# A change to a kernel

A Trainium2 kernel in raw Bass for eight cores. Each change is traced through the code before it is run; then its result is given, and at the end why.

## The inputs

From the reference program:

~~~python
D_MODEL = 1024
BATCH = 1
SEQ = 512
DEPTH = 1
GDN_HEADS = 4
GDN_DK = 64
GDN_DV = 64
GDN_CONV = 4
GDN_CHUNK = 64
MOBA_HEADS = 4
MOBA_HD = 64
MOBA_BLOCK = 256
MOBA_TOPK = 3
MOBA_QCHUNK = 32
MLA_HEADS = 4
MLA_Q_LORA = 192
MLA_KV_LORA = 128
MLA_NOPE = 64
MLA_ROPE = 32
MLA_V = 64
MLA_QBLOCK = 128
ROPE_THETA = 10000.0
S5_GROUP = 16
S5_GROUPS = 16
S5_WIDTH = S5_GROUP * S5_GROUPS
S5_STATE = 64
D_FF = 2816
FFN_CONV = 3
EPS = 1e-6
GDN_W = GDN_HEADS * GDN_DV
MOBA_W = MOBA_HEADS * MOBA_HD
MLA_W = MLA_HEADS * MLA_V
D_MIX = GDN_W + MOBA_W + MLA_W + S5_WIDTH
SPLITS = (GDN_HEADS * GDN_DK, GDN_HEADS * GDN_DK, GDN_W, GDN_W, GDN_HEADS, GDN_HEADS,
          MOBA_W, MOBA_W, MOBA_W,
          MLA_Q_LORA, MLA_KV_LORA, MLA_ROPE,
          S5_WIDTH)
N_IN = sum(SPLITS)
kernel_name = 'hymba_style_hybrid_trunk'
~~~

The reference program's inputs, by name, type and shape, before any split over the cores:

~~~text
x: float32 [1, 512, 1024]
norm1_g: float32 [1, 1024]
w_in: float32 [1, 1024, 2408]
gdn_conv_w: float32 [1, 4, 768]
gdn_a_log: float32 [1, 4]
gdn_dt_bias: float32 [1, 4]
gdn_norm_g: float32 [1, 64]
mla_q_norm_g: float32 [1, 192]
mla_w_uq: float32 [1, 192, 384]
mla_kv_norm_g: float32 [1, 128]
mla_w_ukv: float32 [1, 128, 512]
s5_lam_re: float32 [1, 16, 64]
s5_lam_im: float32 [1, 16, 64]
s5_b_re: float32 [1, 16, 64, 16]
s5_b_im: float32 [1, 16, 64, 16]
s5_c_re: float32 [1, 16, 16, 64]
s5_c_im: float32 [1, 16, 16, 64]
s5_d: float32 [1, 16, 16]
s5_log_dt: float32 [1, 16]
s5_glu_w: float32 [1, 256, 256]
s5_glu_b: float32 [1, 256]
w_out: float32 [1, 1024, 1024]
norm2_g: float32 [1, 1024]
ffn_w_up: float32 [1, 1024, 5632]
ffn_conv_w: float32 [1, 3, 5632]
ffn_w_down: float32 [1, 2816, 1024]
final_norm_g: float32 [1024]
~~~

## The kernel

This version passes the check below. Parts that the changes do not touch are left out, as marked.

~~~python
import math
from contextlib import ExitStack
import numpy as np
import concourse.bass as bass
from concourse import mybir
F32 = mybir.dt.float32
BF16 = mybir.dt.bfloat16
ALU = mybir.AluOpType
ACT = mybir.ActivationFunctionType
AX = mybir.AxisListType
CORES = 8
RING = 3
STRIP = 64
P = 128
L = 512
OWN = L // CORES
HALO = 2
WIN = OWN + HALO
W0 = L - WIN
PAD = WIN
D = 1024
KD = D // P
H = 4
HD = 64
PAIRS = H // 2
CH = 64
NCH = L // CH
QC = 2
QT = QC * CH
CONV = 4
QW = QT + CONV
LEVELS = 6
QLORA, KVLORA, ROPE, MLA_QK = 192, 128, 32, 96
G, GW, NS = 16, 16, 64
ST = G * NS // P
PROBS = 3
BLK = 4
DFF = 2816
JF = DFF // P
UPG = JF // 2
EPS = 1e-6
BIG = 1e30
ROUND = 1.5 * 2.0 ** 23
TWO_PI = (6.28125, 1.9350051879882812e-3, 3.0199159819567529e-7)
A_Q, A_K, A_V, A_Z, A_A, A_B, M_Q, M_K, M_V, C_Q, C_KV, C_KR, S_U = (
    0, 256, 512, 768, 1024, 1028, 1032, 1288, 1544, 1800, 1992, 2120, 2152)
MIX_ORDER = [6, 7, 2, 3, 4, 5, 0, 1]
EARLY = (["mvA"], ["bt"], ["lt0", "lt1"])
FILL = ["mvB", "lt2", "lt3", "uA", "uB", "z 0", "mk0", "z 1", "mk1", "su", "cq", "horner 0", "bu 0",
        "css", "zm", "bu 1", "kvss", "cqn 0", "scan 0", "mlaq", "mlak0", "mlak1", "y 0", "gelu 0",
        "mlavA", "mlavB", "glu 0", "glu 1", "score 0", "score 1", "diag 0", "score 2", "diag 1"]
LEAD = 0
PACE = (0.0, 0.114, 0.339, 0.424, 0.552, 0.625, 0.714, 0.803, 1.0)
CONSTS = [("ident", P), ("zeros", HALO), ("istack", CH), ("blockones", P), ("dmask", CH), ("level", LEVELS * CH),
# ... lines 55 to 59 left out
    _at += _w
CONST_COLS = _at
VECS = [("n1", KD), ("n2", KD), ("conv", CONV * 6), ("qn", 2), ("kvn", 1), ("glub", 2), ("sd", 2), ("gn", 1), ("lre", ST),
        ("lim", ST), ("ldt", ST), ("dtb", 1), ("alog", 1), ("taps", 3 * 2 * JF), ("b", 2 * ST * GW), ("c", 2 * ST * GW)]
VO, _at = {}, 0
for _n, _w in VECS:
    VO[_n] = _at
    _at += _w
VEC_COLS = _at
UNIT = 4 * D
IN_UNITS = 6
U_TOK, U_LATE = 2, 5
U_OUT0 = IN_UNITS
U_FFN0 = U_OUT0 + 2
DPU = 4
DOWNS = -(-JF // DPU)
FFN_ORDER = [("up", 0), ("up", 1)]
for _n in range(DOWNS):
    FFN_ORDER += [("up", _g) for _g in (2 * _n + 2, 2 * _n + 3) if _g < UPG] + [("down", _n)]
UNITS = U_FFN0 + len(FFN_ORDER)
PIECE = 1024
WARM = 3
WUQ, WUKV, WGLU = 2 * D, 3 * D, 3 * D + 512
def constants(core):
    c = np.zeros((P, CONST_COLS), np.float32)
    def put(name, a):
        c[:a.shape[0], CO[name]:CO[name] + a.shape[1]] = a
    r = np.arange(P)
# ... lines 88 to 109 left out
    put("ropec", np.tile(np.concatenate([cos, cos]), (4, 1)))
    put("ropes", np.tile(np.concatenate([-sin, sin]), (4, 1)))
# ... lines 112 to 116 left out
def vectors(a):
    v = np.zeros((P, VEC_COLS), np.float32)
    def put(name, arr, row=0, col=0):
        v[row:row + arr.shape[0], VO[name] + col:VO[name] + col + arr.shape[1]] = arr
    put("n1", a["norm1_g"][0].reshape(KD, P).T)
# ... lines 122 to 128 left out
    put("gn", np.tile(a["gdn_norm_g"][0][:, None], (2, 1)))
    put("lre", a["s5_lam_re"][0].reshape(ST, P).T)
    put("lim", a["s5_lam_im"][0].reshape(ST, P).T)
    put("ldt", np.repeat(a["s5_log_dt"][0].reshape(ST, 2).T, NS, axis=0))
    put("dtb", a["gdn_dt_bias"][0][:, None], row=64)
    put("alog", a["gdn_a_log"][0][:, None])
    put("taps", a["ffn_conv_w"][0].reshape(3 * 2 * JF, P).T)
    for r, name in enumerate(("s5_b_re", "s5_b_im")):
        b = a[name][0].reshape(ST, 2, NS, GW).transpose(1, 2, 0, 3).reshape(P, ST * GW)
# ... lines 138 to 144 left out
    def cols(at, n, width=P):
        t = np.zeros((KD, P, width), np.float32)
        t[:, :, :n] = w_in[:, at:at + n].reshape(KD, P, n)
        return t.transpose(1, 0, 2).reshape(P, KD * width)
    misc = np.zeros((KD, P, P), np.float32)
    for at, col, n in ((0, C_KR, 32), (32, C_KR + 16, 16), (48, C_KR, 16), (64, A_A, 4), (96, A_B, 4)):
        misc[:, :, at:at + n] = w_in[:, col:col + n].reshape(KD, P, n)
    misc = misc.transpose(1, 0, 2).reshape(P, D)
# ... lines 153 to 179 left out
_INS = ["x", "norm1_g", "w_in", "gdn_conv_w", "gdn_a_log", "gdn_dt_bias", "gdn_norm_g", "mla_q_norm_g",
# ... lines 181 to 183 left out
def hybrid_core(nc, a):
    ctx = ExitStack()
    with ctx:
        def sb(name, shape, dt=F32):
            return ctx.enter_context(nc.sbuf_tensor(name, shape, dt))
        def sem(name):
            return ctx.enter_context(nc.semaphore(name))
        def sems(name):
            return [sem(f"{name}{p}") for p in range(PAIRS)]
# ... lines 193 to 197 left out
        fixed = sb("fixed", [P, 3])
        n1 = sb("n1", [P, KD])
        ones = sb("ones", [P, P])
        ident16 = sb("ident16", [WIN, WIN], BF16)
        mask16 = sb("mask16", [WIN, L], BF16)
        misc = sb("misc", [P, L])
        rows = sb("rows", [P, L])
        tok = sb("tok", [P, NCH, 4, 2])
        aneg = sb("aneg", [P, 1])
# ... lines 207 to 211 left out
        GDN = 4 * 2 * L + 3 * L + 2 * 2 * QT
# ... lines 213 to 217 left out
        mov = sb("mov", [P, BLK, 256])
        utok = sb("utok", [P, BLK, 256])
        ckv = sb("ckv", [P, L])
# ... lines 221 to 228 left out
        BC = 2 * ST * 2 * GW
# ... lines 230 to 254 left out
        def frame(k, first=0, n=L):
            return hT[:, k, PAD + first:PAD + first + n]
        blocks_of, stack_of = [], []
        for p in range(PAIRS):
# ... lines 259 to 265 left out
            BLOCKED = at
# ... lines 267 to 276 left out
            stack_of.append(s)
        k0_raw = stack_of[0]["U"].rearrange("p c i -> p (c i)")
        rA, rB = (mov[0:4].rearrange("p b n -> p (b n)")[:, L * n:L * n + L] for n in range(2))
        rC, rD = (utok[0:4].rearrange("p b n -> p (b n)")[:, L * n:L * n + L] for n in range(2))
        squares = s5buf[:, 0:KD * L].rearrange("p (k t) -> p k t", k=KD)
        power = s5buf[:, 0:S5T].rearrange("p (r s t) -> p r s t", r=2, s=ST)
        tmp = s5buf[:, S5T:S5T + 4 * ST * WIN]
# ... lines 284 to 300 left out
        FFN_SLOTS = [S_S5, S_S5BUF, U_LATE % RING, S_GDN, S_GDN + 1, S_GDN + 2, S_FRAME, U_OUT0 % RING,
                     (U_OUT0 + 1) % RING]
        ps = ctx.enter_context(nc.psum_tensor("ps", [P, 8 * L], F32))
        def bank(b, n=L, at=0):
            return ps[:, b * L + at:b * L + at + n]
        both_parts = ps[:, 4 * L:8 * L].rearrange("p (h q c a i) -> p h q c a i", h=2, q=PAIRS, c=NCH // 2, a=2)
        beta_k = utok[:].rearrange("p b n -> p (b n)").rearrange("p (c a i) -> p c a i", c=NCH, a=2)
        YT = ps[0:CH, 2 * L:4 * L].rearrange("p (c n) -> p c n", c=NCH)
        WB = ps[:, 2 * L:4 * L]
        s_x = [sem(f"frame_loaded{k}") for k in range(KD)]
        s_const, s_vec, s_win, s_gain, s_store = (sem(n) for n in (
            "constants_loaded", "vectors_loaded", "window_loaded", "gain_loaded", "stored"))
# ... lines 313 to 315 left out
        side_done, side_used = ({n: sem(f"{n}_{what}") for n in ("qss", "tok")} for what in ("in_psum", "used"))
# ... lines 317 to 323 left out
        conv0, silu_done, row_act, row_dve = (sem(n) for n in (
            "conv_first_tap", "silu_done", "rows_by_scalar", "rows_by_vector"))
# ... lines 326 to 329 left out
        K_NORMED, DECAY_ARG, BETA_K, LT_DONE, KW_KD_DONE, ATT_DONE, BETA_V = range(1, 8)
        K_SUMS, GAMMA, BETA, KK, KQ, V_TOKENS = range(1, 7)
        K_SQUARES, K_FACTOR, G_LAST, G_EXP, K_HALF, K_BLOCKS, DECAY = range(1, 8)
        U_W, W_T, TRANSITIONS, W_STATE, O_PS, O_T = range(1, 7)
        U_DONE, W_DONE, WT_DONE, PT_DONE, O_SQUARES, O_FACTOR = range(1, 7)
        V_NEW, O_SUMS, O_HALF, O_NORMED, MIXED = range(1, 6)
        qd_ready, vbd_ready, m1_ps, m1_ready, x_ready, yt_ps, invT_ready, m2_ps, kv_ps, state_ready = (sems(n) for n in (
            "qd_blocks", "v_blocks", "m1_ps", "m1_ready", "inverse", "inverse_transposed", "inverse_blocks", "m2_ps",
            "state_ps", "state_ready"))
        z_ready = sem("z_silu_ready")
# ... lines 340 to 357 left out
        x3_sq, x3_sum, x3_fac, y_ready = (sem(n) for n in ("x3_squares", "x3_sums", "x3_factor", "out_ready"))
        def C(name, w=None, lo=0, hi=P, off=0):
            return const[lo:hi, CO[name] + off:CO[name] + off + (w or dict(CONSTS)[name])]
        def V(name, col=0, n=1, lo=0, hi=P):
            return vec[lo:hi, VO[name] + col:VO[name] + col + n]
        ident, istack = C("ident"), C("istack")
        S = lambda k: s5p[:, k, :]
        def blocks(t, c):
            return t[:, c].rearrange("p a i -> p (a i)")
        def flat(t):
            return t.rearrange("p c i -> p (c i)")
        def half(t, e):
            return t[HD * e:HD * e + HD]
        def ps3(b, n=NCH, at=0):
            return bank(b, n * CH, at).rearrange("p (c i) -> p c i", c=n)
        PARTS = {n: 8 for n in ("misc", "k0", "v0", "k1", "v1", "ckv", "mk0", "mk1", "mvA", "mvB", "uA", "uB")}
        PARTS.update(q=2, su=2, zm=4, cq=2)
        SUB = {"misc": (0, 0), "k0": (0, 1), "v0": (0, 2), "k1": (0, 3), "v1": (1, 0), "q": (1, 1), "ckv": (1, 3),
               "mk0": (3, 0), "mk1": (3, 1), "su": (3, 2), "zm": (4, 0), "cq": (5, 0)}
        SILU = ["k0", "v0", "q", "k1", "v1"]
        SIDE = {"qss": 2, "tok": 3}
        def done(name):
            return (side_done[name], 1) if name in SIDE else (tile_done, TN[name] + 1)
        def used(name):
            return (side_used[name], 1) if name in SIDE else (tile_used[TN[name] % 2], TN[name] // 2 + 1)
        def tile_bank(name):
            return SIDE[name] if name in SIDE else TN[name] % 2
        slot_of = [u % RING if u < U_FFN0 else FFN_SLOTS[(u - U_FFN0) % len(FFN_SLOTS)] for u in range(UNITS)]
        turn = [slot_of[:u + 1].count(slot_of[u]) for u in range(UNITS)]
        def pieces_of(u):
            if u < U_FFN0:
                return [(piece, UNIT // len(slots[slot_of[u]]) * i) for i, piece in enumerate(slots[slot_of[u]])]
            n = UNIT if u < UNITS - 1 else D * (JF - DPU * (DOWNS - 1))
            return [(weights_at(u, at, PIECE), at) for at in range(0, n, PIECE)]
        def loaded(u):
            return slot_loaded[slot_of[u]], 16 * sum(len(pieces_of(v)) for v in range(u + 1) if slot_of[v] == slot_of[u])
        def slot(u):
            return slots[slot_of[u]][0]
        def weights_at(u, at, n):
            pieces = slots[slot_of[u]]
            piece, at = divmod(at, UNIT // len(pieces))
            return pieces[piece][:, at:at + n]
        def tile(name):
            return [("proj", (name, i)) for i in range(PARTS.get(name, 1))] + [("evac", name)]
        def steps(plan):
            out = []
            for name in plan:
                out += [(name.split()[0], int(name.split()[1]))] if " " in name else tile(name)
            return out
        def chain(p):
            levels = [(s, (p, l)) for l in range(1, LEVELS) for s in ("m1", "m2")]
            return ([("gkk", p), ("gkq", p), ("gv", p), ("m1", (p, 0))] + levels + [("yt", p), ("guw", p), ("gpt", p)]
                    + [("rec", (p, c)) for c in range(NCH - 1)] + [("gws", p), ("gfin", p), ("gout", p), ("gfac", p), ("gouT", p)])
        def woven(main, fill):
            out, n = [], 0
            for m, step in enumerate(main):
                out.append(step)
                part, rest = divmod((m + 1) / len(main) * (len(PACE) - 1), 1)
                part = int(part)
                share = PACE[part] + rest * (PACE[min(part + 1, len(PACE) - 1)] - PACE[part])
                upto = round(len(fill) * share)
                out += fill[n:upto]
                n = upto
            return out
        def side_by_side(first, second):
            out = []
            for m in range(max(len(first), len(second))):
                out += first[m:m + 1] + second[m:m + 1]
            return out
        ORDER = [("rms", 0)] + tile("misc")[:8] + [("s5coef", 0), ("rmssum", 0), ("evac", "misc"), ("norm", 0)]
        ORDER += tile("k0") + tile("v0") + [("s5tab", 0)] + tile("q")
        ORDER += [("silu", "k0"), ("silu", "v0"), ("silu", "q")] + tile("k1") + tile("v1")[:8]
        ORDER += [("rows", 0), ("gnorm", 0)] + tile("qss")[:1] + tile("ckv")[:4] + [("evac", "v1"), ("rows", 1)]
        ORDER += tile("ckv")[4:8] + tile("tok") + [("gates", 0), ("evac", "qss"), ("evac", "ckv")]
        c0, c1 = chain(0), chain(1)
        ORDER += [c0[0], ("silu", "k1"), ("silu", "v1")] + steps(EARLY[0]) + [c0[1]] + steps(EARLY[1])
        ORDER += [c0[2], ("gnorm", 1)] + steps(EARLY[2]) + [c0[3], ("gates", 1)]
        fill = steps(FILL)
        for u in range(2 * H):
# ... lines 437 to 450 left out
        OUTS = [arg for step, arg in ORDER if step == "out"]
        TILES = [arg for step, arg in ORDER if step == "evac" and arg not in SIDE]
        TN = {n: i for i, n in enumerate(TILES)}
        UNIT_FREE = {0: [done("k1")], 1: [done("ckv")], 2: [done("uB")], 3: [done("su")], 4: [done("zm")],
# ... lines 455 to 459 left out
        def slot_free(u):
            if turn[u] > 1:
                return UNIT_FREE[max(v for v in range(u) if slot_of[v] == slot_of[u])]
            first = {S_FRAME: [(pv_done, 2 * H)], S_S5: [(y_ps, 1)], S_S5BUF: [(y_ps, 1)]}
            first.update({S_GDN + n: [(late_dve[p], MIXED) for p in range(PAIRS)] for n in range(3)})
            return first.get(slot_of[u], [])
        def head_of(u):
            return u // H, u % H
        SCALE = (HD ** -0.5, MLA_QK ** -0.5)
# ... lines 469 to 471 left out
        for step, arg in ORDER:
# ... lines 473 to 515 left out
        def _(pe):
            def mm(out, lhsT, rhs, start=True, stop=True):
                return pe.matmul(out, lhsT, rhs, start=start, stop=stop)
            def strips(out, lhsT, rhs, start=True, stop=True):
                for at in range(0, lhsT.shape[-1], STRIP):
                    ins = mm(out[at:at + STRIP], lhsT[:, at:at + STRIP], rhs, start, stop)
                return ins
            def weights_of(name):
                if name in ("misc", "k0", "v0"):
                    pe.wait_ge(first_loaded[SUB[name][1]], 16)
                elif name in SUB:
                    pe.wait_ge(*loaded(SUB[name][0]))
                elif name in ("mvA", "mvB", "uA", "uB"):
                    pe.wait_ge(*loaded(U_TOK))
            def project(name, i):
# ... lines 531 to 559 left out
                    pe.wait_ge(qsq, 1)
                    ins = mm(bank(b, PAIRS * QT), C("blockones"), gqs[:].rearrange("p a t -> p (a t)"))
                elif name == "tok":
                    pe.wait_ge(row_act, 6)
                    pe.wait_ge(row_dve, 3)
                    for c in range(NCH):
                        for e in range(2):
                            ins = mm(ps[64 * e:64 * e + 64, b * L + 8 * c:b * L + 8 * c + 8],
# ... lines 568 to 583 left out
                elif name == "kvss":
                    pe.wait_ge(*used("ckv"))
                    ins = mm(bank(b), ones[:], kvs[:])
                elif name == "mlaq":
# ... lines 588 to 604 left out
            def inverse_transposed(p, l, key):
                s = stack_of[p]
                pe.wait_ge(x_ready[p], l + 1)
                if wide_free[key]:
                    pe.wait_ge(*wide_free[key])
                for c in range(NCH):
                    ins = pe.transpose(YT[:, c, :], s["X"][:, c], ident)
                ins.then_inc(yt_ps[p], 1)
            def col(p, c, w=CH, at=0):
                return bank(4 + p, w, at + w * c)
            mixed = {6: (s5mix, 1), 7: (s5mix, 2), 0: (late_dve[0], MIXED), 1: (late_dve[1], MIXED)}
            mixed.update({2 + pr: (attmix, pr + 1) for pr in range(4)})
            for step, arg in ORDER:
# ... lines 618 to 622 left out
                elif step == "rmssum":
                    pe.wait_ge(sq_added, KD - 1)
                    mm(bank(7), ones[:], squares[:, 0]).then_inc(rms_ps, 1)
                elif step == "proj":
                    project(*arg)
                elif step == "gnorm":
                    p = arg
                    pe.wait_ge(s_const, 16)
                    pe.wait_ge(pre_act[p], K_SQUARES)
                    mm(bank(4 + p), C("blockones"), flat(stack_of[p]["U"])).then_inc(pre_ps[p], 1)
                elif step == "gates":
                    p = arg
                    pe.wait_ge(row_dve, 3)
                    mm(bank(6 + p), C("selbc", P, lo=0, hi=4, off=P * p), rows[0:4, :]).then_inc(pre_ps[p], 1)
                    pe.wait_ge(pre_act[p], K_FACTOR)
                    mm(bank(4 + p), C("selbc", P, lo=32, hi=36, off=P * p), rows[32:36, :]).then_inc(pre_ps[p], 1)
                elif step == "gkk":
                    p = arg
                    b, s = blocks_of[p], stack_of[p]
# ... lines 642 to 664 left out
                        ins = strips(col(p, c), blocks(blocks_of[p]["V"], c), istack)
# ... lines 666 to 853 left out
            def up_group(g, u):
                pe.wait_ge(*loaded(u))
                if g == 1:
                    pe.wait_ge(row_diag, 1)
                    mm(bank(6, WIN), ones[0:WIN], diag[:, 0]).then_inc(row_ps, 1)
                if g >= 2:
                    pe.wait_ge(up_scaled, g - 1)
                for m in range(4):
                    for k in range(KD):
                        ins = strips(bank(4 + g % 2, WIN, WIN * m), weights_at(u, L * k + P * m, P), h2T[:, k],
                                     k == 0, k == KD - 1)
                ins.then_inc(up_done, 1)
            def halves(lhsT, rhs, start, stop):
                for hf in range(2):
                    ins = mm(bank(0)[OWN * hf:OWN * hf + OWN], lhsT, rhs[hf], start, stop)
                return ins
            def down_part(n, u):
                pe.wait_ge(*loaded(u))
                if n == 0:
                    halves(C("ident", OWN, hi=WIN, off=HALO), [x2[:, L * hf:L * hf + L] for hf in range(2)], True, False)
                for j in range(DPU * n, min(DPU * n + DPU, JF)):
                    if j % 2 == 0:
                        pe.wait_ge(g_ready, j // 2 + 1)
                    ins = halves(g_all[:, j], [weights_at(u, D * (j % DPU) + L * hf, L) for hf in range(2)], False,
                                 j == JF - 1)
                ins.then_inc(down_done, 1)
# ... lines 880 to 886 left out
        def _(act):
            chain_n = [0]
            def link(ins):
                chain_n[0] += 1
                ins.then_inc(act_step, 1)
                act.wait_ge(act_step, chain_n[0])
            def use_ln_exp():
                act.preload_act_table_set("natural_log_exp_and_others")
            use_ln_exp()
            act.wait_ge(cleared, 5)
            def inverse_blocks(p):
                for e in range(2):
                    act.activation(half(blocks_of[p]["Y"], e)[:, :, e, :], YT[:, :, CH * e:CH * e + CH],
                                   ACT.Copy).then_inc(invT_ready[p], 1)
            conv_n, mask_done = 0, False
            for step, arg in ORDER:
                if step == "s5coef":
                    act.wait_ge(s_vec, 16)
                    act.activation(S(2), V("ldt", n=ST), ACT.Exp).then_inc(s5_act, 1)
                    act.wait_ge(s5_dve, 1)
                    act.activation(S(9), S(3), ACT.Exp).then_inc(s5_act, 1)
                elif step == "rms":
                    for k in range(KD):
                        act.wait_ge(s_x[k], 16)
                        act.activation(squares[:, k], frame(k), ACT.Square).then_inc(sq_ready, 1)
                elif step == "rmssum":
                    act.wait_ge(rms_ps, 1)
                    link(act.activation(rstd[:], bank(7), ACT.Ln, scale=1.0 / D, bias=fixed[:, 0:1]))
                    act.activation(rstd[:], rstd[:], ACT.Exp, scale=-0.5).then_inc(rstd_ready, 1)
                    act.wait_ge(s_const, 16)
                    act.activation(ident16[:], C("ident", WIN, hi=WIN), ACT.Copy).then_inc(masks16, 1)
                    act.activation(mask16[:], C("mask", hi=WIN), ACT.Copy).then_inc(masks16, 1)
                elif step == "s5tab":
                    act.wait_ge(rms_ps, 1)
                    for s in range(ST):
                        ins = act.activation(power[:, 1, s], C("steps"), ACT.Exp, scale=s5p[:, 3, s:s + 1])
                    ins.then_inc(mag_ready, 1)
                    act.wait_ge(s5_dve, 2)
                    act.activation(S(7), S(6), ACT.Sin).then_inc(s5_act, 1)
                    act.activation(S(8), S(16), ACT.Sin).then_inc(s5_act, 1)
                elif step == "evac":
                    name = arg
                    b = tile_bank(name)
# ... lines 930 to 934 left out
                    if name == "k0":
                        act.wait_ge(*used(name))
                        act.activation(gk[0], k0_raw, ACT.Copy, scale=V("conv", 6 * 3 + 2)).then_inc(conv0, 1)
                    elif name in ("v0", "k1", "v1"):
                        p, j = int(name[1]), "qkv".index(name[0])
                        act.activation((gk if j == 1 else gv)[p], bank(b), ACT.Copy,
                                       scale=V("conv", 6 * 3 + 2 * j + p)).then_inc(conv0, 1)
                    elif name == "q":
                        for p in range(PAIRS):
                            act.activation(gq[:, p], bank(b, QT, QW * p + CONV), ACT.Copy,
                                           scale=V("conv", 6 * 3 + p)).then_inc(conv0, 1)
                    elif name == "qss":
                        act.wait_ge(*done(name))
                        link(act.activation(gqs[:].rearrange("p a t -> p (a t)"), bank(b, PAIRS * QT), ACT.Ln,
                                            bias=fixed[:, 0:1]))
                        act.activation(gqs[:].rearrange("p a t -> p (a t)"), gqs[:].rearrange("p a t -> p (a t)"), ACT.Exp,
                                       scale=-0.5, bias=fixed[:, 1:2]).then_inc(free, 1)
                    elif name == "bt":
                        act.activation(bt.rearrange("p r f n -> p (r f n)"), bank(b), ACT.Copy).then_inc(free, 1)
                    elif name[:2] == "lt":
                        r, s0 = divmod(4 * int(name[2]), ST)
                        act.activation(power[:, r, s0:s0 + 4].rearrange("p s n -> p (s n)"), bank(b), ACT.Copy).then_inc(free, 1)
                    elif name in ("mvA", "mvB"):
                        if name == "mvA":
                            act.wait_ge(row_dve, 3)
                        m = 2 * (name == "mvB")
                        act.activation(mov[:, m:m + 2].rearrange("p m n -> p (m n)"), bank(b), ACT.Copy).then_inc(free, 1)
                    elif name in ("uA", "uB"):
                        act.wait_ge(pre_ps[PAIRS - 1], KK)
# ... lines 964 to 982 left out
                    elif name == "css":
                        act.activation(cqs[:, 0], bank(b, WIN), ACT.Ln, scale=1.0 / QLORA, bias=fixed[:, 0:1]).then_inc(free, 1)
                        act.wait_ge(*used(name))
                        act.activation(cqs[:, 0], cqs[:, 0], ACT.Exp, scale=-0.5).then_inc(cq_fac, 1)
                    elif name == "kvss":
                        act.activation(kvs[:], bank(b), ACT.Ln, scale=1.0 / KVLORA, bias=fixed[:, 0:1]).then_inc(free, 1)
                        act.wait_ge(*used(name))
                        act.activation(kvs[:], kvs[:], ACT.Exp, scale=-0.5).then_inc(kv_fac, 1)
                    elif name == "mlaq":
                        for h in range(H):
# ... lines 993 to 1014 left out
                        act.activation(gqs[:].rearrange("p a t -> p (a t)"), t, ACT.Square).then_inc(qsq, 1)
                elif step == "rows" and arg == 0:
                    act.wait_ge(*used("misc"))
                    act.activation(rA, misc[64:68, :], ACT.Identity, bias=V("dtb", lo=64, hi=68)).then_inc(row_act, 1)
                    act.activation(rC, misc[96:100, :], ACT.Tanh, scale=0.5).then_inc(row_act, 1)
                    act.wait_ge(row_act, 1)
                    link(act.activation(rB, rA, ACT.Abs))
                    use_ln_exp()
                    act.activation(aneg[0:4], V("alog", hi=4), ACT.Exp).then_inc(row_act, 1)
                    link(act.activation(rB, rB, ACT.Exp, scale=-1.0))
                    act.activation(rB, rB, ACT.Ln, bias=fixed[0:4, 2:3]).then_inc(row_act, 1)
                elif step == "rows":
                    act.wait_ge(row_dve, 2)
                    act.activation(rB, rows[0:4, :], ACT.Exp).then_inc(row_act, 1)
                    act.activation(rows[96:100, :], rD, ACT.Exp).then_inc(row_act, 1)
                elif step == "gnorm":
                    p = arg
                    t = flat(stack_of[p]["U"])
                    if p:
                        use_ln_exp()
                    act.wait_ge(silu_done, SILU.index(f"k{p}") + 1)
                    act.activation(t, gk[p], ACT.Square).then_inc(pre_act[p], 1)
                    act.wait_ge(pre_ps[p], K_SUMS)
                    link(act.activation(t, bank(4 + p), ACT.Ln, bias=fixed[:, 0:1]))
                    act.activation(t, t, ACT.Exp, scale=-0.5).then_inc(pre_act[p], 1)
                elif step == "gates":
                    p = arg
                    b, s = blocks_of[p], stack_of[p]
                    act.wait_ge(pre_ps[p], GAMMA)
                    act.activation(glast[p][:], ps3(6 + p)[:, :, CH - 1], ACT.Exp).then_inc(pre_act[p], 1)
                    act.activation(expg[p][:], bank(6 + p, QT, L - QT), ACT.Exp).then_inc(pre_act[p], 1)
                    act.wait_ge(pre_dve[p], K_NORMED)
                    act.wait_ge(blocks_clear, 2)
# ... lines 1048 to 1050 left out
                    act.wait_ge(pre_dve[p], DECAY_ARG)
                    act.activation(flat(s["DT"]), flat(s["DT"]), ACT.Exp).then_inc(pre_act[p], 1)
                elif step in ("m1", "yt"):
                    p, l = (arg, LEVELS) if step == "yt" else arg
# ... lines 1055 to 1057 left out
                elif step == "guw":
                    p = arg
                    act.wait_ge(late_ps[p], U_W)
                    act.activation(flat(stack_of[p]["U"]), bank(4 + p), ACT.Copy).then_inc(late_act[p], 1)
                    act.activation(blocks_of[p]["W"].rearrange("p c a i -> p (c a i)"), WB, ACT.Copy,
                                   scale=-1.0).then_inc(late_act[p], 1)
# ... lines 1064 to 1127 left out
            def tile_of(g, m):
                return m // 2 * JF + 2 * g + m % 2
# ... lines 1130 to 1135 left out
                                   scale=V("taps", 2 * 2 * JF + tile_of(g, m))).then_inc(up_tap, 1)
# ... lines 1137 to 1145 left out
        def _(dve):
            chain_n = [0]
            def link(ins):
                chain_n[0] += 1
                ins.then_inc(dve_step, 1)
                dve.wait_ge(dve_step, chain_n[0])
            def taps(dst, b, at, col, name):
                for tap, back in ((2, 1), (1, 2), (0, 3)):
                    n = dst.shape[1]
                    skip = max(0, back - at)
                    src = k0_raw[:, 0:n - skip] if name == "k0" else bank(b, n - skip, at + skip - back)
                    ins = dve.scalar_tensor_tensor(dst[:, skip:], src,
                                                   V("conv", 6 * tap + col), dst[:, skip:], ALU.mult, ALU.add)
                    if back < 3:
                        link(ins)
                return ins
            def tokc(q, p, e=None):
                v = tok[:] if e is None else tok[64 * e:64 * e + 64]
                return v[:, :, q, p:p + 1].broadcast_to([P if e is None else 64, NCH, CH])
            conv_n = 0
            for step, arg in ORDER:
                if step == "s5coef":
                    dve.wait_ge(s_vec, 16)
                    dve.tensor_scalar(S(0), V("lre", n=ST), -1e-4, None, ALU.min)
                    link(dve.tensor_copy(S(1), V("lim", n=ST)))
# ... lines 1171 to 1180 left out
                    link(dve.scalar_tensor_tensor(S(16), S(6), -1.0, S(6), ALU.mult, ALU.max))
                    dve.tensor_scalar(S(16), S(16), -1.0, math.pi / 2, ALU.mult, ALU.add).then_inc(s5_dve, 1)
                    link(dve.tensor_tensor(S(12), S(0), S(0), ALU.mult))
                    link(dve.tensor_tensor(S(13), S(1), S(1), ALU.mult))
                    link(dve.tensor_tensor(S(12), S(12), S(13), ALU.add))
                    link(dve.reciprocal(S(13), S(12)))
                elif step == "rms":
                    dve.wait_ge(s_n1, 16)
                    for k in range(KD):
                        dve.wait_ge(sq_ready, k + 1)
                        dve.tensor_scalar(frame(k), frame(k), n1[:, k:k + 1], None, ALU.mult).then_inc(gained, 1)
                        if k > 1:
                            dve.wait_ge(sq_added, k - 1)
                        if k:
                            dve.tensor_tensor(squares[:, 0], squares[:, 0], squares[:, k], ALU.add).then_inc(sq_added, 1)
                elif step == "norm":
                    for k in range(KD):
                        if k < KD - 1:
                            dve.wait_ge(raw_used, k + 1)
                        else:
                            dve.wait_ge(*done("k0"))
                        dve.tensor_tensor(frame(k), frame(k), rstd[:], ALU.mult).then_inc(h_ready, 1)
                elif step == "s5tab":
                    dve.wait_ge(s5_act, 4)
                    link(dve.tensor_tensor(S(10), S(9), S(8), ALU.mult))
                    link(dve.tensor_tensor(S(11), S(9), S(7), ALU.mult))
# ... lines 1207 to 1223 left out
                    link(dve.tensor_tensor(bbar[:, 1], bbar[:, 1], bbar[:, 2], ALU.add))
                    dve.wait_ge(s_const, 16)
                    for r in range(2):
                        for g in range(2):
                            ins = dve.tensor_scalar(bbd[:, r, :, g, :], bbar[:, r], C("bmask", 1, off=g), None, ALU.mult)
                    ins.then_inc(bbd_ready, 1)
                elif step == "evac":
# ... lines 1231 to 1244 left out
                    elif name in ("v0", "k1", "v1"):
                        p, j = int(name[1]), "qkv".index(name[0])
                        conv_n += 1
                        dve.wait_ge(conv0, conv_n)
                        taps((gk if j == 1 else gv)[p], b, 0, 2 * j + p, name).then_inc(free, 1)
                    elif name == "q":
                        conv_n += PAIRS
# ... lines 1252 to 1258 left out
                    elif name == "tok":
                        dve.wait_ge(*done(name))
                        dve.tensor_copy(tok[:].rearrange("p c q r -> p (c q r)"), bank(b, 8 * NCH)).then_inc(free, 1)
                    elif name == "mlaq":
                        dve.wait_ge(q_copied, H)
# ... lines 1264 to 1270 left out
                        dve.tensor_tensor(ropet[0:32, 0], misc[0:32], C("ropec", hi=32), ALU.mult)
                        link(dve.tensor_tensor(ropet[0:32, 1], misc[32:64], C("ropes", lo=32, hi=64), ALU.mult))
                        dve.tensor_tensor(k96[HD:MLA_QK, 0], ropet[0:32, 0], ropet[0:32, 1], ALU.add).then_inc(krot, 1)
                elif step == "rows" and arg == 0:
                    dve.wait_ge(row_act, 4)
                    dve.wait_ge(cleared, 5)
                    link(dve.scalar_tensor_tensor(rA, rA, 0.0, rB, ALU.max, ALU.add))
                    link(dve.tensor_scalar(rA, rA, aneg[0:4], -1.0, ALU.mult, ALU.mult))
                    dve.tensor_tensor_scan(rows[0:4, :], C("scanmask", hi=4), rA, 0.0, ALU.mult, ALU.add).then_inc(row_dve, 1)
                    link(dve.tensor_scalar(rC, rC, 0.5, 0.5, ALU.mult, ALU.add))
                    dve.tensor_copy(rows[32:36, :], rC)
                    dve.wait_ge(row_dve, 1)
                    gam = rows[0:4, :].rearrange("p (c i) -> p c i", c=NCH)
                    dve.tensor_tensor(rD.rearrange("p (c i) -> p c i", c=NCH),
                                      gam[:, :, CH - 1:CH].broadcast_to([4, NCH, CH]), gam, ALU.subtract).then_inc(row_dve, 1)
                elif step == "rows":
                    dve.wait_ge(row_act, 5)
                    dve.tensor_tensor(rows[64:68, :], rC, rB, ALU.mult).then_inc(row_dve, 1)
                elif step == "gates":
                    p = arg
                    s = stack_of[p]
                    dve.wait_ge(pre_act[p], K_FACTOR)
                    dve.tensor_tensor(gk[p], gk[p], flat(s["U"]), ALU.mult).then_inc(pre_dve[p], 1)
                    dve.wait_ge(*used("tok"))
                    dve.wait_ge(pre_ps[p], GAMMA)
                    dve.wait_ge(pre_act[p], G_EXP)
                    link(dve.tensor_tensor(s["DT"], ps3(6 + p), tokc(0, p), ALU.subtract))
                    dve.scalar_tensor_tensor(s["DT"], s["DT"], 0.0, C("dmask").unsqueeze(1).broadcast_to([P, NCH, CH]),
                                             ALU.min, ALU.add).then_inc(pre_dve[p], 1)
                    dve.wait_ge(pre_dve[p], K_NORMED)
                    dve.wait_ge(pre_ps[p], BETA)
                    if p == 0:
                        dve.wait_ge(row_act, 6)
                        dve.wait_ge(row_dve, 3)
                    dve.tensor_tensor(beta_k[:, :, 0], gk[p].rearrange("p (c i) -> p c i", c=NCH), ps3(4 + p),
                                      ALU.mult).then_inc(pre_dve[p], 1)
                elif step == "gkk":
# ... lines 1308 to 1332 left out
                    dve.tensor_tensor(stack_of[p]["U"], ps3(4 + p), tokc(1, p), ALU.mult).then_inc(pre_dve[p], 1)
# ... lines 1334 to 1478 left out
        def _(pool):
            chain_n = [0]
            def link(ins):
                chain_n[0] += 1
                ins.then_inc(pool_step, 1)
                pool.wait_ge(pool_step, chain_n[0])
            def copy(out, src):
                return pool.tensor_scalar(out, src, 1.0, 0.0, ALU.mult, ALU.add)
# ... lines 1487 to 1501 left out
            for step, arg in ORDER:
# ... lines 1503 to 1527 left out
                elif step == "gates":
                    p = arg
                    if p == 0:
                        pool.wait_ge(s_const, 16)
                        pool.wait_ge(row_act, 6)
                        pool.wait_ge(row_dve, 3)
                        copy(beta_k[:, :, 1], istack.unsqueeze(1).broadcast_to([P, NCH, CH])).then_inc(identity_set, 1)
                    pool.wait_ge(pre_act[p], G_EXP)
                    pool.wait_ge(q_ready, 1)
# ... lines 1537 to 1597 left out
def kernel(**inputs):
# ... lines 1599 to 1610 left out
    aps = {n: nc.dram_tensor(n, arr.shape, F32, kind="ExternalInput").ap() for n, arr in maps[0].items()}
    aps["out"] = nc.dram_tensor("out", (OWN, D), F32, kind="ExternalOutput").ap()
# ... lines 1613 to 1616 left out
~~~

## The check

Each version is built for the chip and then run in the instruction-level simulator with its race detector on. The run must end, and the outputs must be finite and agree with the reference within bounds. A version can fail by a data race, a semaphore race, a deadlock, NaN or inf, wrong values, a read of memory that it has not written, or a refusal by the build. The simulator fills memory that was never written with NaN and refuses most reads of bytes that still belong to an earlier tile. The race detector takes semaphore waits and drains, with what follows from them, as order. Queue order serves between TensorE's matmuls and transposes, except in the row-tile case below; on another engine it does not order a compute instruction's write after an earlier compute instruction's read, whatever the distance. It also counts as data races, when nothing orders them, two engines on one PSUM bank and 32-partition quadrant, reads included; two matmuls from different row tiles of one tiling mode into one bank and quadrant; and two Pool instructions in which different Q7 cores both read or both write the same 16 partitions, the cores being counted from each operand's start partition. A wait on an engine's compute instruction covers its earlier compute instructions. Most reads of SBUF or PSUM bytes last written under another tensor's name are refused, padding included.

## Change 1, to the kernel above

~~~diff
--- before.py
+++ after.py
@@ -60,7 +60,7 @@
     _at += _w
 CONST_COLS = _at
 VECS = [("n1", KD), ("n2", KD), ("conv", CONV * 6), ("qn", 2), ("kvn", 1), ("glub", 2), ("sd", 2), ("gn", 1), ("lre", ST),
-        ("lim", ST), ("ldt", ST), ("dtb", 1), ("alog", 1), ("taps", 3 * 2 * JF), ("b", 2 * ST * GW), ("c", 2 * ST * GW)]
+        ("lim", ST), ("ldt", ST), ("dtb", 1), ("alog", 1), ("sign", 1), ("taps", 3 * 2 * JF), ("b", 2 * ST * GW), ("c", 2 * ST * GW)]
 VO, _at = {}, 0
 for _n, _w in VECS:
     VO[_n] = _at
@@ -131,7 +131,9 @@
     put("lim", a["s5_lam_im"][0].reshape(ST, P).T)
     put("ldt", np.repeat(a["s5_log_dt"][0].reshape(ST, 2).T, NS, axis=0))
     put("dtb", a["gdn_dt_bias"][0][:, None], row=64)
-    put("alog", a["gdn_a_log"][0][:, None])
+    put("alog", a["gdn_a_log"][0][:, None], row=64)
+    put("sign", np.ones((H, 1), np.float32), row=64)
+    put("sign", -np.ones((H, 1), np.float32), row=96)
     put("taps", a["ffn_conv_w"][0].reshape(3 * 2 * JF, P).T)
     for r, name in enumerate(("s5_b_re", "s5_b_im")):
         b = a[name][0].reshape(ST, 2, NS, GW).transpose(1, 2, 0, 3).reshape(P, ST * GW)
@@ -277,6 +279,7 @@
             stack_of.append(s)
         k0_raw = stack_of[0]["U"].rearrange("p c i -> p (c i)")
         rA, rB = (mov[0:4].rearrange("p b n -> p (b n)")[:, L * n:L * n + L] for n in range(2))
+        gate_arg, gate_log = (mov[0:100].rearrange("p b n -> p (b n)")[64:100, L * n:L * n + L] for n in range(2))
         rC, rD = (utok[0:4].rearrange("p b n -> p (b n)")[:, L * n:L * n + L] for n in range(2))
         squares = s5buf[:, 0:KD * L].rearrange("p (k t) -> p k t", k=KD)
         power = s5buf[:, 0:S5T].rearrange("p (r s t) -> p r s t", r=2, s=ST)
@@ -333,6 +336,7 @@
         U_W, W_T, TRANSITIONS, W_STATE, O_PS, O_T = range(1, 7)
         U_DONE, W_DONE, WT_DONE, PT_DONE, O_SQUARES, O_FACTOR = range(1, 7)
         V_NEW, O_SUMS, O_HALF, O_NORMED, MIXED = range(1, 6)
+        GATE_LOGS, GAMMAS, LAST_LESS_GAMMA, BETA_DECAY = range(1, 5)
         qd_ready, vbd_ready, m1_ps, m1_ready, x_ready, yt_ps, invT_ready, m2_ps, kv_ps, state_ready = (sems(n) for n in (
             "qd_blocks", "v_blocks", "m1_ps", "m1_ready", "inverse", "inverse_transposed", "inverse_blocks", "m2_ps",
             "state_ps", "state_ready"))
@@ -424,13 +428,13 @@
             for m in range(max(len(first), len(second))):
                 out += first[m:m + 1] + second[m:m + 1]
             return out
-        ORDER = [("rms", 0)] + tile("misc")[:8] + [("s5coef", 0), ("rmssum", 0), ("evac", "misc"), ("norm", 0)]
-        ORDER += tile("k0") + tile("v0") + [("s5tab", 0)] + tile("q")
-        ORDER += [("silu", "k0"), ("silu", "v0"), ("silu", "q")] + tile("k1") + tile("v1")[:8]
-        ORDER += [("rows", 0), ("gnorm", 0)] + tile("qss")[:1] + tile("ckv")[:4] + [("evac", "v1"), ("rows", 1)]
-        ORDER += tile("ckv")[4:8] + tile("tok") + [("gates", 0), ("evac", "qss"), ("evac", "ckv")]
+        ORDER = [("rms", 0)] + tile("misc")[:8] + [("s5coef", 0), ("rmssum", 0), ("evac", "misc"), ("norm", 0), ("rows", 0)]
+        ORDER += tile("k0") + [("rows", 1)] + tile("v0") + [("rows", 2), ("s5tab", 0)] + tile("q")
+        ORDER += [("rows", 3), ("silu", "k0"), ("silu", "v0"), ("silu", "q")] + tile("k1") + tile("tok") + [("s5bar", 0)]
+        ORDER += tile("v1")[:4] + [("gnorm", 0)] + tile("v1")[4:6] + tile("qss")[:1] + tile("v1")[6:]
+        ORDER += [("gates", 0), ("evac", "qss"), ("s5mag", 0)] + tile("ckv")[:6]
         c0, c1 = chain(0), chain(1)
-        ORDER += [c0[0], ("silu", "k1"), ("silu", "v1")] + steps(EARLY[0]) + [c0[1]] + steps(EARLY[1])
+        ORDER += [c0[0]] + tile("ckv")[6:] + [("silu", "k1"), ("silu", "v1")] + steps(EARLY[0]) + [c0[1]] + steps(EARLY[1])
         ORDER += [c0[2], ("gnorm", 1)] + steps(EARLY[2]) + [c0[3], ("gates", 1)]
         fill = steps(FILL)
         for u in range(2 * H):
@@ -560,8 +564,8 @@
                     pe.wait_ge(qsq, 1)
                     ins = mm(bank(b, PAIRS * QT), C("blockones"), gqs[:].rearrange("p a t -> p (a t)"))
                 elif name == "tok":
-                    pe.wait_ge(row_act, 6)
-                    pe.wait_ge(row_dve, 3)
+                    pe.wait_ge(row_act, 3)
+                    pe.wait_ge(row_dve, BETA_DECAY)
                     for c in range(NCH):
                         for e in range(2):
                             ins = mm(ps[64 * e:64 * e + 64, b * L + 8 * c:b * L + 8 * c + 8],
@@ -632,9 +636,10 @@
                     mm(bank(4 + p), C("blockones"), flat(stack_of[p]["U"])).then_inc(pre_ps[p], 1)
                 elif step == "gates":
                     p = arg
-                    pe.wait_ge(row_dve, 3)
+                    pe.wait_ge(row_dve, BETA_DECAY)
                     mm(bank(6 + p), C("selbc", P, lo=0, hi=4, off=P * p), rows[0:4, :]).then_inc(pre_ps[p], 1)
                     pe.wait_ge(pre_act[p], K_FACTOR)
+                    pe.wait_ge(row_act, 3)
                     mm(bank(4 + p), C("selbc", P, lo=32, hi=36, off=P * p), rows[32:36, :]).then_inc(pre_ps[p], 1)
                 elif step == "gkk":
                     p = arg
@@ -917,13 +922,14 @@
                     act.activation(ident16[:], C("ident", WIN, hi=WIN), ACT.Copy).then_inc(masks16, 1)
                     act.activation(mask16[:], C("mask", hi=WIN), ACT.Copy).then_inc(masks16, 1)
                 elif step == "s5tab":
+                    act.wait_ge(s5_dve, 2)
+                    act.activation(S(7), S(6), ACT.Sin).then_inc(s5_act, 1)
+                    act.activation(S(8), S(16), ACT.Sin).then_inc(s5_act, 1)
+                elif step == "s5mag":
                     act.wait_ge(rms_ps, 1)
                     for s in range(ST):
                         ins = act.activation(power[:, 1, s], C("steps"), ACT.Exp, scale=s5p[:, 3, s:s + 1])
                     ins.then_inc(mag_ready, 1)
-                    act.wait_ge(s5_dve, 2)
-                    act.activation(S(7), S(6), ACT.Sin).then_inc(s5_act, 1)
-                    act.activation(S(8), S(16), ACT.Sin).then_inc(s5_act, 1)
                 elif step == "evac":
                     name = arg
                     b = tile_bank(name)
@@ -956,7 +962,7 @@
                         act.activation(power[:, r, s0:s0 + 4].rearrange("p s n -> p (s n)"), bank(b), ACT.Copy).then_inc(free, 1)
                     elif name in ("mvA", "mvB"):
                         if name == "mvA":
-                            act.wait_ge(row_dve, 3)
+                            act.wait_ge(row_dve, BETA_DECAY)
                         m = 2 * (name == "mvB")
                         act.activation(mov[:, m:m + 2].rearrange("p m n -> p (m n)"), bank(b), ACT.Copy).then_inc(free, 1)
                     elif name in ("uA", "uB"):
@@ -1015,23 +1021,24 @@
                         act.activation(gqs[:].rearrange("p a t -> p (a t)"), t, ACT.Square).then_inc(qsq, 1)
                 elif step == "rows" and arg == 0:
                     act.wait_ge(*used("misc"))
-                    act.activation(rA, misc[64:68, :], ACT.Identity, bias=V("dtb", lo=64, hi=68)).then_inc(row_act, 1)
-                    act.activation(rC, misc[96:100, :], ACT.Tanh, scale=0.5).then_inc(row_act, 1)
-                    act.wait_ge(row_act, 1)
-                    link(act.activation(rB, rA, ACT.Abs))
-                    use_ln_exp()
-                    act.activation(aneg[0:4], V("alog", hi=4), ACT.Exp).then_inc(row_act, 1)
-                    link(act.activation(rB, rB, ACT.Exp, scale=-1.0))
-                    act.activation(rB, rB, ACT.Ln, bias=fixed[0:4, 2:3]).then_inc(row_act, 1)
-                elif step == "rows":
-                    act.wait_ge(row_dve, 2)
+                    act.wait_ge(s_vec, 16)
+                    act.activation(aneg[64:68], V("alog", lo=64, hi=68), ACT.Exp)
+                    link(act.activation(gate_arg, misc[64:100, :], ACT.Identity, bias=V("dtb", lo=64, hi=100),
+                                        scale=V("sign", lo=64, hi=100)))
+                    link(act.activation(gate_log, gate_arg, ACT.Abs))
+                    link(act.activation(gate_log, gate_log, ACT.Exp, scale=-1.0))
+                    act.activation(gate_log, gate_log, ACT.Ln, bias=fixed[64:100, 2:3]).then_inc(row_act, 1)
+                elif step == "rows" and arg == 2:
+                    act.wait_ge(row_dve, GATE_LOGS)
+                    act.activation(rC, gate_arg[32:36], ACT.Exp, scale=-1.0)
+                    act.activation(rows[32:36, :], gate_arg[32:36], ACT.Exp, scale=-1.0)
+                    act.wait_ge(row_dve, LAST_LESS_GAMMA)
                     act.activation(rB, rows[0:4, :], ACT.Exp).then_inc(row_act, 1)
                     act.activation(rows[96:100, :], rD, ACT.Exp).then_inc(row_act, 1)
                 elif step == "gnorm":
                     p = arg
                     t = flat(stack_of[p]["U"])
-                    if p:
-                        use_ln_exp()
+                    use_ln_exp()
                     act.wait_ge(silu_done, SILU.index(f"k{p}") + 1)
                     act.activation(t, gk[p], ACT.Square).then_inc(pre_act[p], 1)
                     act.wait_ge(pre_ps[p], K_SUMS)
@@ -1200,7 +1207,7 @@
                         else:
                             dve.wait_ge(*done("k0"))
                         dve.tensor_tensor(frame(k), frame(k), rstd[:], ALU.mult).then_inc(h_ready, 1)
-                elif step == "s5tab":
+                elif step == "s5bar":
                     dve.wait_ge(s5_act, 4)
                     link(dve.tensor_tensor(S(10), S(9), S(8), ALU.mult))
                     link(dve.tensor_tensor(S(11), S(9), S(7), ALU.mult))
@@ -1271,20 +1278,20 @@
                         dve.tensor_tensor(ropet[0:32, 0], misc[0:32], C("ropec", hi=32), ALU.mult)
                         link(dve.tensor_tensor(ropet[0:32, 1], misc[32:64], C("ropes", lo=32, hi=64), ALU.mult))
                         dve.tensor_tensor(k96[HD:MLA_QK, 0], ropet[0:32, 0], ropet[0:32, 1], ALU.add).then_inc(krot, 1)
-                elif step == "rows" and arg == 0:
-                    dve.wait_ge(row_act, 4)
+                elif step == "rows" and arg == 1:
+                    dve.wait_ge(row_act, 1)
                     dve.wait_ge(cleared, 5)
-                    link(dve.scalar_tensor_tensor(rA, rA, 0.0, rB, ALU.max, ALU.add))
-                    link(dve.tensor_scalar(rA, rA, aneg[0:4], -1.0, ALU.mult, ALU.mult))
+                    dve.scalar_tensor_tensor(gate_arg, gate_arg, 0.0, gate_log, ALU.max, ALU.add).then_inc(row_dve, 1)
+                    dve.wait_ge(row_dve, GATE_LOGS)
+                    link(dve.tensor_scalar(rA, gate_arg[0:4], aneg[64:68], -1.0, ALU.mult, ALU.mult))
+                    dve.wait_ge(s_const, 16)
                     dve.tensor_tensor_scan(rows[0:4, :], C("scanmask", hi=4), rA, 0.0, ALU.mult, ALU.add).then_inc(row_dve, 1)
-                    link(dve.tensor_scalar(rC, rC, 0.5, 0.5, ALU.mult, ALU.add))
-                    dve.tensor_copy(rows[32:36, :], rC)
-                    dve.wait_ge(row_dve, 1)
+                    dve.wait_ge(row_dve, GAMMAS)
                     gam = rows[0:4, :].rearrange("p (c i) -> p c i", c=NCH)
                     dve.tensor_tensor(rD.rearrange("p (c i) -> p c i", c=NCH),
                                       gam[:, :, CH - 1:CH].broadcast_to([4, NCH, CH]), gam, ALU.subtract).then_inc(row_dve, 1)
-                elif step == "rows":
-                    dve.wait_ge(row_act, 5)
+                elif step == "rows" and arg == 3:
+                    dve.wait_ge(row_act, 2)
                     dve.tensor_tensor(rows[64:68, :], rC, rB, ALU.mult).then_inc(row_dve, 1)
                 elif step == "gates":
                     p = arg
@@ -1300,8 +1307,8 @@
                     dve.wait_ge(pre_dve[p], K_NORMED)
                     dve.wait_ge(pre_ps[p], BETA)
                     if p == 0:
-                        dve.wait_ge(row_act, 6)
-                        dve.wait_ge(row_dve, 3)
+                        dve.wait_ge(row_act, 3)
+                        dve.wait_ge(row_dve, BETA_DECAY)
                     dve.tensor_tensor(beta_k[:, :, 0], gk[p].rearrange("p (c i) -> p c i", c=NCH), ps3(4 + p),
                                       ALU.mult).then_inc(pre_dve[p], 1)
                 elif step == "gkk":
@@ -1529,8 +1536,8 @@
                     p = arg
                     if p == 0:
                         pool.wait_ge(s_const, 16)
-                        pool.wait_ge(row_act, 6)
-                        pool.wait_ge(row_dve, 3)
+                        pool.wait_ge(row_act, 3)
+                        pool.wait_ge(row_dve, BETA_DECAY)
                         copy(beta_k[:, :, 1], istack.unsqueeze(1).broadcast_to([P, NCH, CH])).then_inc(identity_set, 1)
                     pool.wait_ge(pre_act[p], G_EXP)
                     pool.wait_ge(q_ready, 1)
~~~

### Trace

1. The hunks, in order.
 - VECS gains column "sign"; "alog" moves to rows 64–67; "sign" is +1 on rows 64–67 and −1 on 96–99.
 - gate_arg and gate_log are views of mov, partitions 64–99, columns 0–511 and 512–1023.
 - row_dve gets names 1..4.
 - ORDER: rows splits into steps 0..3 and moves earlier; tok moves ahead of v1; s5tab splits into s5tab, s5bar and s5mag; ckv is cut 6/2.
 - PE tok and gates wait on row_act 3 and row_dve 4.
 - ACT: the sines stay in s5tab and the magnitudes move to s5mag; the mvA wait becomes 4; rows is rewritten; gnorm always preloads.
 - DVE: s5bar, rows 1 and rows 3; the gates waits are renumbered. The Pool gates waits are renumbered.

2. Space and offsets. VECS summed 718 columns (74 before taps, 132 taps, 512 for b and c) and now sums 719, four bytes more. V() and put() both go through VO, so later offsets move together. The vector packing is partly left out, but its growth is one column.

3. Does the arithmetic hold? ACT forms `sign*misc + dtb` on 64–99. Rows 64–67 give a + dt_bias. Rows 96–99 give −b, since v starts at zero and dtb is put only at row 64. Rows 68–95 have zero scale and bias, and the misc weights there are zero. The log is ln(1+exp(−|x|)), and DVE adds max(x,0), giving softplus. Then `rA = gate_arg[0:4] * aneg[64:68] * -1` is −exp(alog)·softplus(a+dtb), as before. Beta becomes exp(−softplus(−b)), the sigmoid of b, equal to the old 0.5·tanh(b/2)+0.5. Values agree.

4. Operands. Views start at 64 with 36 partitions, in SBUF, fp32. `scalar_tensor_tensor(gate_arg, gate_arg, 0.0, gate_log...)` has both tensor inputs in quadrant 2. The tensor_scalar input and its pointer aneg both start at 64; its output starts at 0. rows 3 reads rC and rB, both at 0. The Trainium skill's VectorE page describes the mixed-quadrant hang only for two SBUF inputs starting in different quadrants, so none of these forms it. `gate_arg[32:36]` is partitions 96–99 and ACT writes it to 32–35, each starting at a quadrant.

5. Is everything on 64–99 written first? misc is behind `used("misc")`, vec behind s_vec, and aneg[64:68] is written by ACT's Exp. fixed column 2 was read on rows 0–3 only; its fill is left out, though it is declared [P, 3] and its other columns are read on all rows. The misc evacuation extent is also left out. Neither printed line shows a gap.

6. The row_act count: Ln gives 1, exp(gamma) gives 2, exp(rD) gives 3. The aneg Exp has no increment, but DVE waits row_act 1 and a wait on an engine's compute instruction covers its earlier compute instructions. The row_dve count: gate sum 1, scan 2, rD 3, rows[64:68] 4. Each semaphore has one incrementing engine, and increments 1 to 3 are ordered by waits: before the scan comes row_dve 1, before rD comes row_dve 2, and before 4 comes row_act 2, which ACT reaches after LAST_LESS_GAMMA. No wait can be met by a different increment.

7. ACT chain in rows 0: Identity to Abs to Exp to Ln, each linked before the next. DVE's in-place write of gate_arg waits row_act 1, after ACT's Abs read. ACT's two exponentials wait row_dve 1. DVE's rA write is on partitions 0–3, disjoint from gate_arg, and the link precedes the scan.

8. Does mvA overwrite mov too soon? `act.wait_ge(row_dve, BETA_DECAY)` follows DVE's row_act 2 wait, which covers ACT's own reads of gate_arg. DVE's read of rB ends with increment 4. That closes the write-after-read even on one engine. For utok, Pool and DVE wait row_act 3 and row_dve 4 before beta_k, covering ACT's rD read and DVE's rC read.

9. rows[32:36] is now written by ACT. The clearing is covered by ACT's opening `act.wait_ge(cleared, 5)`. PE's gates mm on rows[0:4] has row_dve 4; the one on rows[32:36] has the added row_act 3. tok waits both.

10. Constants: tok now precedes gnorm on PE, where the printed s_const wait stands. Does tok read const unordered? DVE's new `dve.wait_ge(s_const, 16)` comes before the scan, and PE's row_dve 4 wait follows from it. The scan's own scanmask read is covered by the same line, which matters because s5bar now runs later.

11. Deadlock walk over the gate path. ACT rows 0 needs misc used, which DVE does before norm. DVE norm needs done("k0"), from PE alone. DVE evac k0 needs ACT's copy, after rows 0. DVE rows 1 needs row_act 1, already issued. ACT rows 2 comes after ACT's v0 copy and needs row_dve 3, which DVE gives before evac v0. DVE rows 3 needs row_act 2. PE tok needs 3 and 4, both earlier in their streams. DVE evac tok precedes gates. No cycle.

12. Tile counts: the evac order outside SIDE is misc, k0, v0, q, k1, v1, ckv, unchanged. ckv is tile 6 in bank 0, behind k1 (tile 4); v1 is tile 5 behind q. tok sits in bank 3 and qss in bank 2, apart from gnorm's bank 4 and gates' 6. Splitting ckv around gkk keeps all eight parts, and `ckv[6:]` carries the evac. ACT's gnorm needs PE's gnorm, after only four v1 parts, so that closes too.

13. s5 split. The sines read S(6) and S(16) behind s5_dve 2 as before; s5bar waits s5_act 4 (Exp, Exp, Sin, Sin). s5mag reads S(3), behind the earlier s5_dve wait, and overwrites squares behind rms_ps. The order change matters: s5_act 4 formerly covered the magnitudes too, and now it does not; mag_ready does. The consumer of mag_ready is left out (in DVE's 1207–1223, Pool's 1503–1527 or elsewhere). Were DVE to wait for it in s5bar, ACT's gates step, before s5mag, would wait on K_NORMED and stall. The printed s5bar lines build bbar and bbd from S rows, and no printed line needs power there. EARLY's lt tiles come after s5mag. This remains the unseen risk.

14. Activation tables: rows 0 uses Exp and Ln before the sines, after the opening preload and Exp. gnorm 0 preloads again after the sines and silu. The Trainium skill's ScalarE page puts cheap fillers such as abs and identity in every set.

15. Weighing: no printed line gives a fault. The riskiest new access is ACT's read of gate_arg and its later overwrite by mvA, closed by `act.wait_ge(row_dve, BETA_DECAY)`. The largest residual doubt is the hidden mag_ready consumer. The forecast is a pass.

Verdict before the run: it passes the check (chance of passing: 77 in 100).

### Result

The version passed the check. It also gave the right result on a Trainium2 chip.

## Why change 1 passed

A near version deadlocked:

~~~text
DeadlockException: Deadlock detected!
simulate(): machine quiescent with 43 timeline(s) still parked — deadlock:
  core 0 I-2494: parked on SemWait { wait: SyncWait { sync_type: semaphore, id: 125, ant_name: Some("tile_in_psum"), wait_mode: sem_ge_imm, wait_value: Some(6), wait_reg: None }, receive_overhead_ns: 8 }
  core 0 I-297: parked on SemWait { wait: SyncWait { sync_type: semaphore, id: 157, ant_name: Some("operands_by_scalar0"), wait_mode: sem_ge_imm, wait_value: Some(1), wait_reg: None }, receive_overhead_ns: 29 }
[cut]
~~~

From that version to this one:

~~~diff
--- before.py
+++ after.py
@@ -1040,9 +1040,4 @@
                     t = flat(stack_of[p]["U"])
                     use_ln_exp()
-                elif step == "gnorm":
-                    p = arg
-                    t = flat(stack_of[p]["U"])
-                    if p:
-                        use_ln_exp()
                     act.wait_ge(silu_done, SILU.index(f"k{p}") + 1)
                     act.activation(t, gk[p], ACT.Square).then_inc(pre_act[p], 1)
~~~

The change could most easily have broken at ACT's `gnorm` arm. PE's `gnorm` runs `pe.wait_ge(pre_act[p], K_SQUARES)` with K_SQUARES = 1, and the only instruction that supplies that count is `act.activation(t, gk[p], ACT.Square).then_inc(pre_act[p], 1)`. The passing version has one arm, so `use_ln_exp()` is followed directly by the silu wait and that Square.

The near version had two arms testing `step == "gnorm"`. By the rule of Python's if/elif chain, which comes from the code, only the first runs. It set `p` and `t`, preloaded the tables and ended. The Square and what followed it were unreachable.

The message fits. I-297 is parked on "operands_by_scalar0" at 1, likely PE's wait on `pre_act[0]`, whose naming line is left out. I-2494 waits for "tile_in_psum" at 6. v1 is tile index 5, so its count is 6, and four of its eight parts stand behind PE's `gnorm` in `ORDER`, so it could not finish.

The new gate path holds too: `pe.wait_ge(row_act, 3)` and `pe.wait_ge(row_dve, BETA_DECAY)` meet counts given by instructions earlier in ACT's and DVE's streams. The version also gave the right result on the chip.

The trace in hindsight. The forecast was right. Steps 6, 8, 11 and 12 decided it: counts of 3 and 4, the reuse of `mov`, and no cycle. Checked against the code, the recounts agree: 718 columns became 719, ckv is tile 6 in bank 0, and v1 is tile 5.

Step 12 says ACT's `gnorm` needs PE's, but never asks the reverse, whether ACT's Square is reached, which is where the near version failed. Steps 5 and 13 rested on left-out lines. The pass settles both doubts: the filled extent of `fixed` and `misc`, and that the hidden `mag_ready` consumer does not stall the run.

To carry over. When a change edits one arm of a long if/elif chain that emits each engine's stream, check that no two arms take the same step and `arg`, and that every increment another engine waits for is still emitted.
